# A change to a kernel

A Trainium2 kernel in raw Bass. Each change is traced through the code before it is run; then its result is given, and at the end why.

## The inputs

From the reference program:

~~~python
D_MODEL = 1024
BATCH = 1
SEQ = 256
DEPTH = 2
N_MIXERS = 4
N_META = 16
Q_BLOCK = 128
EPS = 1e-6
POOL_WINDOWS = (2, 4, 8, 16)
N_POOL_GROUPS = len(POOL_WINDOWS)
POOL_GROUP = D_MODEL // N_POOL_GROUPS
N_HEADS = 16
HEAD_DIM = D_MODEL // N_HEADS
MLA_HEADS = 16
MLA_Q_RANK = 384
MLA_KV_RANK = 256
MLA_NOPE = 64
MLA_ROPE = 32
MLA_V = 64
ROPE_THETA = 10000.0
D_FF = ((-(-8 * D_MODEL // 3) + 255) // 256) * 256
DEPTH_2 = 1
GRID_W = 64
CTX_LEN = 256
HEAD_DIM_2 = 64
NA_HEADS = 8
NA_WIDTH = NA_HEADS * HEAD_DIM_2
NA_WIN_H = 8
NA_WIN_W = 16
HY_WIDTH = D_MODEL // 2
HY_ORDER = 2
HY_SHORT = 3
HY_EMB = 33
HY_BANDS = (HY_EMB - 1) // 2
HY_FFN = 64
HY_FAST_DECAY = 0.3
HY_SLOW_DECAY = 1.5
HY_TARGET = 1e-2
HY_FILTER_SCALE = 0.008
HY_PROJ = (HY_ORDER + 1) * HY_WIDTH
FFN_HIDDEN = -(-(8 * D_MODEL) // (3 * 256)) * 256
N_MOD = 6
RMS_EPS = 1e-6
NEG_INF = -1e30
IN_WIDTH = 3 * NA_WIDTH + HY_PROJ + 2 * D_MODEL
_drawn_inputs = setup_inputs
def setup_inputs(seed=0):
    out = dict(first_inputs(seed))
    for name, value in second_inputs(seed + 1).items():
        if name != "x":
            out[name + "_2"] = value
    return out
def setup_inputs(seed=0):
    import zlib
    import numpy as np
    out = dict(_drawn_inputs(seed))
    spreads = {}
    factors = {'norm_mix': 2.685,
     'norm_ffn': 3.273,
     'pool_scale': 3.194,
     'final_norm': 2.719,
     'norm1_g_2': 8.0,
     'norm2_g_2': 31.6,
     'na_rpb_2': 64.0,
     'hy_conv_b_2': 8.0,
     'hy_sin_freq_2': 8.0,
     'final_g_2': 7.871}
    for name, (base, spread) in spreads.items():
        noise = np.random.default_rng([zlib.crc32(name.encode()), seed]).standard_normal(out[name].shape)
        drawn = base * np.exp(spread * noise) if base else spread * noise
        out[name] = __import__('jax').numpy.asarray(drawn.astype(out[name].dtype))
    for name, factor in factors.items():
        out[name] = (out[name] * factor).astype(out[name].dtype)
    return out
~~~

## The kernel

This version passes the check below. Parts that the changes do not touch are left out, as marked.

~~~python
from contextlib import ExitStack
import numpy as np
import concourse.bass as bass
from concourse import mybir
ACT = mybir.ActivationFunctionType
ALU = mybir.AluOpType
F32 = mybir.dt.float32
F32R = mybir.dt.float32r
# ... lines 9 to 14 stand in the diff
        self.sem, self.n, self.at = sem, 0, {}
class Issued:
    def __init__(self, inst):
        self.inst = inst
    def then_inc(self, signal, *moments, by=1):
        signal.n += by
        for m in moments:
            if self.inst is None:
                assert m not in signal.at, m
                signal.at[m] = signal.n
            assert signal.at[m] == signal.n, m
        if self.inst is not None:
            self.inst.then_inc(signal.sem, by)
class Engine:
    def __init__(self, e=None):
        self.e, self.seen, self.loaded = e, {}, None
        self.next_half, self.over, self.spent = 0, set(), 0
    def wait_ge(self, signal, moment):
        if self.e is None:
            return
        value = signal.at[moment]
        if self.seen.get(id(signal), 0) < value:
            self.e.wait_ge(signal.sem, value)
            self.seen[id(signal)] = value
    def table(self, name):
        if self.loaded != name:
            self.loaded = name
            if self.e is not None:
                self.e.preload_act_table_set(name)
    def act(self, out, src, func, **kw):
        return Issued(self.e and self.e.activation(out, src, func, **kw))
    def tt(self, out, a, b, op):
        return Issued(self.e and self.e.tensor_tensor(out, a, b, op))
    def stt(self, out, in0, scalar, in1, op0, op1):
        return Issued(self.e and self.e.scalar_tensor_tensor(out=out, in0=in0, scalar=scalar, in1=in1, op0=op0, op1=op1))
    def ts(self, out, src, s1, s2, op0, op1=None):
        if op1 is None:
# ... lines 52 to 76 left out
D, DT, T1, TR, M0 = 1024, 8, 272, 256, 16
FT = 22
# ... lines 79 to 86 left out
class Stream:
# ... lines 88 to 133 left out
    def slots(self):
        first, last = self.half_of(("gate", 0)), self.half_of(("out", 0))
        order = list(range(6))
        self.slot, self.before, holds = {}, {}, {}
        self.freed5 = None
        for h in range(self.halves):
# ... lines 140 to 146 left out
            if h == 11:
                todo.append(("w3", 0))
            if h == 29:
                todo.append(("w3", 1))
            for x in todo:
                s = order.pop(0)
                order.append(s)
                self.slot[x], self.before[x] = s, holds.get(s)
                holds[s] = x
    def raws(self):
        ahead = {}
        for n in range(1, 9):
            ahead.setdefault(1 + (4 + 2 * n) + 2, []).append(("ada", n))
        for d in range(7):
            ahead.setdefault(23 + (22 * (d + 1) + 15) // 16 + 1, []).append(("ada", 9 + d))
        for j in range(8):
            ahead.setdefault(50 + (2 + 2 * j) + 2, []).append(("ada", 16 + j))
        ahead.setdefault(6, []).append(("w3", 0))
        ahead.setdefault(15, []).append(("w3", 1))
        self.loads = [(("w", 0), 0), (("w", 1), 1), (("w", 2), 2), (("dft0", 0), 0), (("w", 3), 3), (("ada", 0), 4)]
        k = 0
        for c in range(4, self.halves // 2):
            for x in ahead.get(c, []) + [("w", c)]:
                self.loads.append((x, (1, 0, 2)[k % 3]))
                k += 1
        self.raw, self.raw_before, holds = {}, {}, {}
        for x, s in self.loads:
            self.raw[x], self.raw_before[x] = s, holds.get(s)
            holds[s] = x
class Kernel:
    def __init__(self, nc, ins, out):
        self.nc, self.ins, self.out = nc, ins, out
        self.ctx = ExitStack()
        self.S = {n: Signal(self.ctx.enter_context(nc.semaphore(n))) for n in SIGNALS}
        self.W = Stream()
        self.names = 0
        self.kd = nc.dram_tensor("spectra", [2, 128, 2048], F32, kind="Internal").ap()
        self.memory()
    def at(self, name, off, cols, dt=F32, parts=128):
        self.names += 1
# ... lines 187 to 199 stand in the diff
        self.sb_end = nc.sbuf_usable_end - self.sb0
        o = 0
        def put(name, cols, dt=F32, parts=128):
            nonlocal o
            t = self.at(name, o, cols, dt, parts)
            o += 4 * cols
            return t
        self.cst = self.cols = put("cst", 384)
        self.ident = self.cst[:, NCOLS:NCOLS + 128]
        self.identb = put("identb", 128, BF16)
        self.ones = put("ones", 128)
        self.mod = put("mod", 96)
        self.csil = put("csil", DT * 32)
        self.R = [put(f"r{i}", T1) for i in range(2)]
# ... lines 214 to 226 stand in the diff
        put = self.area(self.w0, self.sb_end)
# ... lines 228 to 234 stand in the diff
        self.memory_filters()
        self.memory_sb()
        self.memory_context()
        self.memory_second()
        self.memory_tail()
    def hidden(self, n):
        return (self.at("hh", self.h0, FT * n, F32R), self.at("hl", self.h0 + 4 * FT * n, FT * n, F32R))
    def memory_start(self):
        put = self.area(self.h0, self.w0)
        self.xtok = [put(f"xt{j}", 1024, F32, ROWS[j]) for j in range(3)]
        self.al = [self.at(f"al{j}", self.h0 + 4096 * j, 1024, F32R, ROWS[j]) for j in range(3)]
        self.ah = [put(f"ah{j}", 1024, F32R, ROWS[j]) for j in range(3)]
        self.sqt = [put(f"sqt{j}", 1024, F32, ROWS[j]) for j in range(2)]
        self.band = put("band", 12 * T1, F32R, 96)
        self.H = [self.hidden(T1), self.hidden(TR), self.hidden(TR)]
    def memory_filters(self):
        put = self.area(self.w1, self.w_tail)
        mlp = self.area(self.w1, self.w1 + 16384)
        self.fz = mlp("fz", 384, parts=64)
# ... lines 254 to 260 stand in the diff
        self.tf, self.tg = put("tf", 512), put("tg", 512)
        self.evs, self.odd = [put(f"ev{i}", 512) for i in (0, 1)], put("odd", 512)
    def col(self, name, i=0, n=1):
        c = COLS[name] + i
        return self.cols[:, c:c + n]
    def xs(self, n, t0=0, w=None):
        w = w or n
        return ([self.XH[:, d * n + t0:d * n + t0 + w] for d in range(DT)],
                [self.XL[:, d * n + t0:d * n + t0 + w] for d in range(DT)])
    def x_tile(self, d, t0, n):
        return self.X[:, d * T1 + t0:d * T1 + t0 + n]
    def sync_load(self, D, x):
        kind, n = x
        slot = self.W.raw[x]
        before = self.W.raw_before[x]
        if before is not None:
            b = before[1]
            if before[0] == "w":
                for h in (2 * b, 2 * b + 1):
                    D.wait_ge(self.low_signal(h), ("half", h))
            elif before[0] == "ada":
                D.wait_ge(self.S["ada_p"], ("mm", b))
            elif before[0] == "dft0":
                D.wait_ge(self.S["filt_g"], ("tabs",))
            else:
                D.wait_ge(self.S["w_lo_pool"], ("w3", b))
        if slot == 3:
            D.wait_ge(self.S["pooled"], ("pooled", 7))
        src = {"w": lambda: self.ins["w"][n], "ada": lambda: self.ins["ada"][n], "dft0": lambda: self.ins["dft0"],
               "w3": lambda: self.ins["w3"][n]}[kind]()
        t = self.raw[slot]
        D.dma(t[:, :src.shape[-1]], src).then_inc(self.S[f"raw{slot}"], x, by=16)
    def on_pool(self, h):
        g = self.W.half_of(("gate", 0))
        return h < 2 or (g <= h < g + 16 and (h - g) % 3 == 2)
    def low_signal(self, h):
        return self.S["w_lo_pool" if self.on_pool(h) else "w_lo"]
    def half_spent(self, E, use):
        b = self.W.before[use]
        if b is None:
# ... lines 301 to 305 left out
        else:
            E.wait_ge(self.S["hy_v"], ("ml", 3))
# ... lines 308 to 321 left out
    def casts(self, A, spent):
        W = self.W
        while A.next_half < W.halves:
            b = W.before[("half", A.next_half)]
            if b is not None and not (b[1] < spent if b[0] == "half" else b in A.over):
# ... lines 327 to 331 left out
        s = self.W.slot[use]
        E.wait_ge(self.S["w_hi"], use)
        E.tt(self.wl[s][:, :], src, self.wh[s][:, :].bitcast(F32), ALU.subtract).then_inc(signal, use)
    def rests(self, V, spent, late=False):
        W = self.W
        if late:
            V.spent, spent = spent, V.spent
        V.spent = max(V.spent, spent)
        while V.next_half < W.halves:
            b = W.before[("half", V.next_half)]
            if b is not None and not (b[1] < spent if b[0] == "half" else b in V.over):
                break
            h = V.next_half
            if not self.on_pool(h):
                self.rest(V, ("half", h), self.S["w_lo"])
            V.next_half += 1
    def project(self, P, name, out, xh, xl, tile, lo=0, hi=None):
        W = self.W
        total = W.tiles[name]
        hi = total if hi is None else hi
        for t in range(lo, hi):
            i = W.base[name] + t
            h, c = i // 8, slice(128 * (i % 8), 128 * (i % 8) + 128)
            s = W.slot[("half", h)]
            P.wait_ge(self.low_signal(h), ("half", h))
            if tile is not None:
                P.wait_ge(*tile(t))
            P.mm(out, self.wh[s][:, c], xh[t], t == 0, False)
            P.mm(out, self.wl[s][:, c], xh[t], False, False)
            o = P.mm(out, self.wh[s][:, c], xl[t], False, t == total - 1)
            moments = []
            if i % 8 == 7:
                moments.append(("half", h))
            if t == total - 1:
                moments.append(name)
            if moments:
                o.then_inc(self.S["proj"], *moments)
# ... lines 369 to 381 stand in the diff
        self.mask = area("mask", 136, BF16)
        self.us = [area(f"u{i}", T1) for i in range(4)]
        self.cs = [area(f"c{i}", T1) for i in range(3)]
# ... lines 385 to 399 stand in the diff
        self.VH, self.VL = put("vvh", 2048, F32R), put("vvl", 2048, F32R)
        self.Z, self.G1, self.G2 = put("z", 1024), put("g1", 1024), put("g2", 1024)
        self.cmask, self.skew = put("cmask", 256), [put("skew0", 384)]
        w = self.area(self.w0 + 12 * T1, self.w1)
        self.rope, self.tmp = w("rope", 640), [w(f"tmp{i}", 256) for i in range(3)]
# ... lines 405 to 415 stand in the diff
        self.vhv = self.VH[:, :].rearrange("p (k c) -> p k c", k=4)
        self.vlv = self.VL[:, :].rearrange("p (k c) -> p k c", k=4)
    def memory_tail(self):
        hb = self.area(self.h0, self.w0)
        self.SA, self.SH = hb("sgna", 2048), hb("sghy", 2048)
        self.KS = [hb(f"ks{i}", 2048) for i in range(2)]
        hb("skip", 3072)
        self.ab = [hb("ab0", 512)]
        x = self.area(self.w0 + 12 * T1, self.w1)
        self.ab += [x(f"ab{i}", 512) for i in (1, 2, 3)]
        for i, k in enumerate((5, 11)):
# ... lines 427 to 438 stand in the diff
        self.emptied[bank] = emptied
        return self.ps[bank]
    def next_bank(self, P, name, emptied):
        b = self.banks[self.ring % len(self.banks)]
        self.ring += 1
        self.bank[name] = b
        return self.claim(P, b, emptied)
    def norm_square(self, A, N, d, t0, n, prev, table=None):
        S, x = self.S, self.x_tile(d, t0, n)
        if table:
            A.table(table)
        A.wait_ge(S["x_add"], (N, d))
        if d == 0:
            if prev:
                A.wait_ge(S["norm_p"], ("sum", prev))
            A.act(self.acc[:, :n], x, ACT.Square).then_inc(S["norm_a"], ("sq", N, d))
        else:
            if d > 2:
                A.wait_ge(S["norm_g"], ("acc", N, d - 2))
            A.act(self.sq[d % 2][:, :n], x, ACT.Square).then_inc(S["norm_a"], ("sq", N, d))
    def norm_acc(self, G, N, d, n):
        S = self.S
        G.wait_ge(S["norm_a"], ("sq", N, d))
        if d > 1:
            G.wait_ge(S["norm_g"], ("acc", N, d - 1))
        G.tt(self.acc[:, :n], self.acc[:, :n], self.sq[d % 2][:, :n], ALU.add).then_inc(S["norm_g"], ("acc", N, d))
    def norm_sum(self, P, N, n):
        S = self.S
        ps = self.claim(P, 7, (S["norm_v"], ("u", N)))[:, :n]
        P.wait_ge(S["st_v"], ("ones",))
        P.wait_ge(S["norm_g"], ("acc", N, 6))
        P.mm(ps, self.ones[:, :], self.acc[:, :n], True, False)
        P.wait_ge(S["norm_a"], ("sq", N, 7))
        P.mm(ps, self.ones[:, :], self.sq[1][:, :n], False, True).then_inc(S["norm_p"], ("sum", N))
    def rsqrt_act(self, A, N, ps, n, prev):
        S, (a, b, c) = self.S, self.rt
# ... lines 475 to 482 left out
        S, (a, b, c) = self.S, self.rt
# ... lines 484 to 501 left out
    def add_x(self, V, N, d, t0, n, src, name, scale=None):
        S, x = self.S, self.x_tile(d, t0, n)
        V.wait_ge(S["proj"], name)
        if scale is None:
# ... lines 506 to 509 left out
        S = self.S
# ... lines 511 to 518 left out
        S = self.S
# ... lines 520 to 540 left out
        S, s = self.S, slice(d * T1, (d + 1) * T1)
# ... lines 542 to 545 left out
        S, sm, X = self.S, self.small, self.X
# ... lines 547 to 624 left out
    def start_act(self, A):
        S, sm = self.S, self.small
# ... lines 627 to 666 left out
        def odd(d):
# ... lines 668 to 672 left out
        high(3), high(4), high(5), sq(0), even(0), high(6), sq(1), gained(1), high(7), odd(1), sq(2), even(2)
        A.wait_ge(S["raw0"], ("dft0", 0))
        A.act(self.tb[0][:, :], self.raw[0][:, :512], ACT.Copy).then_inc(S["filt_a"], ("tabs",))
        sq(3), gained(3), sq(4), odd(3), even(4), sq(5), gained(5), sq(6), even(6), odd(5)
        self.one_cast(A)
        sq(7), gained(7), odd(7)
# ... lines 679 to 683 left out
        S = self.S
# ... lines 685 to 711 left out
        S, name = self.S, ("up", L, f, i)
# ... lines 713 to 717 left out
            tile = lambda t: (S["norm_g" if t % 2 else "norm_v"], ("xl", "f0", t))
        self.project(P, name, self.ps[self.bank[name]][:, :n], xh, xl, tile, lo, hi)
    def up_act(self, A, L, n, f, between=None):
        S, (g, u, hf) = self.S, self.fr[f % 2]
# ... lines 722 to 730 left out
    def up_dve(self, V, L, N, R, n, f, between=None):
        S, (g, u, hf) = self.S, self.fr[f % 2]
        if f > 1:
            V.wait_ge(S["ffn_v"], ("hl", L, f - 2))
# ... lines 735 to 751 left out
        V.tt(self.H[L][1][:, s], hf[:, :n], self.H[L][0][:, s].bitcast(F32), ALU.subtract).then_inc(
            S["ffn_v"], ("hl", L, f))
    def down_group(self, P, L, N, n, d):
        S, name = self.S, ("down", L, d)
        b = self.next_bank(P, name, (S["x_add"], (N, d)))
        hh, hl = [[t[:, f * n:(f + 1) * n] for f in range(FT)] for t in self.H[L]]
        self.project(P, name, b[:, :n], hh, hl, lambda f: (S["ffn_v"], ("hl", L, f)))
# ... lines 759 to 788 left out
        S = self.S
# ... lines 790 to 842 left out
        S = self.S
# ... lines 844 to 857 left out
        S = self.S
# ... lines 859 to 866 left out
        S, arg, tt, kk = self.S, self.farg, self.ftt, self.fkk
# ... lines 868 to 887 left out
    def mlp_act(self, A, layer):
        S = self.S
# ... lines 890 to 894 left out
        if layer:
            A.wait_ge(S["filt_a"], ("hid", 1))
            A.act(self.hst[0:64, :], self.hid[:, :], ACT.Copy).then_inc(S["filt_a"], ("hst",))
    def mlp_rest(self, V):
        S = self.S
        V.wait_ge(S["filt_a"], ("hst",))
        V.tt(self.hst[64:128, :], self.hid[:, :], self.hst[0:64, :].bitcast(F32), ALU.subtract).then_inc(
            S["filt_v"], ("hst",))
    def taps_pe(self, P, n, tt):
        S, W = self.S, self.W
        s = W.slot[("w3", n)]
        P.wait_ge(S["filt_v"], ("hst",))
        P.wait_ge(S["w_lo_pool"], ("w3", n))
        for dr in (0, 1):
            bank = self.claim(P, 3 + dr, (S["filt_v"], ("tg" if dr else "tf", n, tt)))
            c = slice(512 * dr, 512 * (dr + 1))
            t = self.hst[:, 128 * tt:128 * (tt + 1)]
# ... lines 912 to 914 left out
    def taps_dve(self, V, n, tt):
        S, dc, c = self.S, self.decay[:, 512 * tt:512 * (tt + 1)], COLS["hy_m"] + tt
        before = (n, 0) if tt else (n - 1, 1)
# ... lines 918 to 923 left out
        V.stt(self.tg[:, :], self.ps[4][:, :], self.cols[:, c:c + 1], dc, ALU.mult, ALU.mult).then_inc(
# ... lines 925 to 930 left out
    def taps_pool(self, G, n, tt):
        S, ev, (hs, hl, ds, dl) = self.S, self.evs[tt], self.hsd
# ... lines 933 to 942 left out
        G.tt(hl[:, s], ev[:, :], hs[:, s].bitcast(F32), ALU.subtract).then_inc(S["filt_g"], ("hl", n, tt))
# ... lines 944 to 946 left out
    def taps_act(self, A, n, tt):
        S, (hs, hl, ds, dl) = self.S, self.hsd
# ... lines 949 to 955 left out
    def spectra_pe(self, P, n, i):
        S = self.S
# ... lines 958 to 960 left out
        for par in (0, 1):
            bank = self.claim(P, 3 + par, (S["filt_a"], ("odd", n, i)) if par else (S["filt_v"], ("sp", n, i, 1)))
# ... lines 963 to 966 left out
    def spectra_act(self, A, n, i):
        S = self.S
# ... lines 969 to 971 left out
        A.act(self.odd[:, :], self.ps[4][:, :], ACT.Copy).then_inc(S["filt_a"], ("odd", n, i))
    def spectra_dve(self, V, n, i):
        S = self.S
        V.wait_ge(S["filt_a"], ("odd", n, i))
        V.wait_ge(S["filt_g"], ("dl", n, 1))
        for m in (0, 1):
            if i:
                V.wait_ge(S[f"st_kd{m}"], ("kd", n, 0))
            V.tt(self.evs[m][:, :], self.ps[3][:, :], self.odd[:, :], ALU.subtract if m else ALU.add).then_inc(
                S["filt_v"], ("sp", n, i, m))
    def spectra_pool(self, G, n, i):
        S = self.S
# ... lines 984 to 988 left out
        S, k = self.S, n % 8
# ... lines 990 to 999 left out
        S = self.S
# ... lines 1001 to 1005 left out
        S = self.S
# ... lines 1007 to 1011 left out
    def ada_dve(self, V, j):
        S, cb = self.S, COLS["b_ada"] + 16 * j
        V.wait_ge(S["ada_p"], ("tr", j))
        for i in (0, 1):
            V.tt(self.mod[:, 48 * i + 16 * j:48 * i + 16 * j + 16].rearrange("p (g t) -> p g t", g=4),
                 self.ps[5][:, :].rearrange("p (t g c) -> p g t c", t=4, g=4)[:, :, :, i:i + 1].rearrange(
                     "p g t o -> p g (t o)"),
                 self.cols[:, cb:cb + 16].rearrange("p (g t) -> p g t", g=4), ALU.add).then_inc(
# ... lines 1020 to 1031 left out
        S, f = self.S, self.vf[p % 2]
# ... lines 1033 to 1042 left out
    def scores_pe(self, P, p, h, qt):
        S = self.S
        (qh, ql), (kh, kl) = self.sq_[p % 2], self.sk_[p % 2]
# ... lines 1046 to 1051 left out
        P.wait_ge(S["sb_v"], ("kl", p))
        P.wait_ge(S["sb_v"], ("ql", p, h))
        P.mm(b[:, :n], qh[:, c], kh[:, :n], True, False)
        P.mm(b[:, :n], qh[:, c], kl[:, :n], False, False)
        P.mm(b[:, :n], ql[:, c], kh[:, :n], False, False)
        P.mm(b[:, c0:w], self.identb[:, :], self.mask[:, :w - c0], False, True).then_inc(S["sb_p"], ("s", p, h, qt))
    def turns_pe(self, P, p, h, qt):
        S, a = self.S, self.as_[2 * h + qt]
        if qt == 0:
            self.claim(P, 5 + h, (S["sb_v"], ("atl", p, h)))
# ... lines 1062 to 1064 left out
        P.wait_ge(S["sb_a"], ("at", p, h, qt))
# ... lines 1066 to 1072 left out
    def out_pe(self, P, p):
        S, out = self.S, self.ps[7][:, 256:512]
        vh, vl, th, tl = self.sv[p % 2]
        tah, tal = self.stail[p % 2]
        P.wait_ge(S["sb_v"], ("vl", p))
        P.wait_ge(S["sb_v"], ("wtl", p, 1))
        P.wait_ge(S["sb_v"], ("ttl", p))
        for h in (0, 1):
            ah, al = self.sat[(2 * p + h) % 3]
            P.wait_ge(S["sb_v"], ("atl", p, h))
            for t in (0, 1):
                c = slice(256, 512) if t == 0 else slice(0, 256)
                w = slice(192 * t + 64 * h, 192 * t + 64 * h + 128)
                P.mm(out, vh[:, w], ah[:, c], h + t == 0, False)
                P.mm(out, vh[:, w], al[:, c], False, False)
                P.mm(out, vl[:, w], ah[:, c], False, False)
# ... lines 1089 to 1092 left out
        S = self.S
# ... lines 1094 to 1153 left out
    def sb_pool(self, G):
        S = self.S
# ... lines 1156 to 1164 left out
        for s in self.sat:
            for t in s:
                G.memset(t[:, 0:128].bitcast(F32), 0.0)
        for s in self.sv:
# ... lines 1169 to 1173 left out
    def sb_act(self, A):
        S, W = self.S, self.W
# ... lines 1176 to 1182 left out
        def kh(p):
# ... lines 1184 to 1186 left out
            A.act(self.sk_[p % 2][0][:, :], self.kf[p % 2][:, :], ACT.Copy).then_inc(S["sb_a"], ("kh", p))
        def vh(p):
            h, _, th, _ = self.sv[p % 2]
# ... lines 1190 to 1194 left out
            A.act(self.pad(h), b[0:120, 0:256].rearrange("p (t k c) -> p t k c", t=2, k=2), ACT.Copy).then_inc(
                S["sb_a"], ("vh", p))
# ... lines 1197 to 1222 left out
        def weights(p, h, qt):
# ... lines 1224 to 1230 left out
            A.act(self.as_[i][:, :w], self.cs[(4 * p + i) % 3][:, :w], ACT.Exp).then_inc(S["sb_a"], ("at", p, h, qt))
        def ath(p, h):
# ... lines 1233 to 1236 left out
            A.act(self.sat[(2 * p + h) % 3][0][:, 128:512], self.ps[5 + h][0:120, 128:512], ACT.Copy).then_inc(
                S["sb_a"], ("ath", p, h))
# ... lines 1239 to 1248 left out
        for p in (0, 1):
            qh(p, 0), qh(p, 1), kh(p)
            self.casts(A, W.spent(("k", p)))
        for p in range(8):
            if p == 7:
                vh(7)
# ... lines 1255 to 1257 left out
            if p < 7:
                vh(p)
# ... lines 1260 to 1270 left out
            ath(p, 0)
            weights(p, 1, 1)
            if p < 6:
                self.casts(A, W.spent(("k", p + 2)))
                kh(p + 2)
            ath(p, 1)
# ... lines 1277 to 1290 left out
    def sb_dve(self, V):
        S, W, R = self.S, self.W, self.R[0]
# ... lines 1293 to 1305 left out
        def kvf(k, p):
            f = (self.kf if k == "k" else self.vf)[p % 2]
            if p > 1:
                V.wait_ge(*((S["sb_v"], ("kl", p - 2)) if k == "k" else (S["sb_p"], ("vt", p - 2))))
# ... lines 1310 to 1312 left out
        def kl(p):
            h, l = self.sk_[p % 2]
            V.wait_ge(S["sb_v"], ("kf", p))
            V.wait_ge(S["sb_a"], ("kh", p))
            V.tt(l[:, :], self.kf[p % 2][:, :], h[:, :].bitcast(F32), ALU.subtract).then_inc(S["sb_v"], ("kl", p))
        def vl(p):
            h, l, th, tl = self.sv[p % 2]
            b = self.ps[self.bank[("vt", p)]]
            V.wait_ge(S["sb_a"], ("wth", p, 1))
            V.tt(self.pad(l), b[0:120, 0:256].rearrange("p (t k c) -> p t k c", t=2, k=2), self.pad(h).bitcast(F32),
                 ALU.subtract).then_inc(S["sb_v"], ("vl", p))
# ... lines 1324 to 1334 left out
        def later(p, h, qt):
            _, c, l = part(p, h, qt)
            k = 4 * p + 2 * h + qt - 3
            if k >= 0:
                V.wait_ge(S["sb_a"], ("at", k // 4, k // 2 % 2, k % 2))
# ... lines 1340 to 1345 left out
        def atl(p, h):
            ah, al = self.sat[(2 * p + h) % 3]
            V.wait_ge(S["sb_a"], ("ath", p, h))
            V.tt(al[:, 128:512], self.ps[5 + h][0:120, 128:512], ah[:, 128:512].bitcast(F32), ALU.subtract).then_inc(
                S["sb_v"], ("atl", p, h))
# ... lines 1351 to 1360 left out
        for p in (0, 1):
            qf(p), kvf("k", p), ql(p, 0), ql(p, 1), kl(p)
# ... lines 1363 to 1365 left out
        for p in range(8):
            if p == 7:
                vl(7)
            soft(p, 0, 0), soft(p, 0, 1), later(p, 0, 0), later(p, 0, 1), kept(p, 0, 0), kept(p, 0, 1)
            if p < 7:
                vl(p)
# ... lines 1372 to 1385 left out
            atl(p, 0)
            if p < 6:
                kl(p + 2)
            if p < 7:
                kvf("v", p + 1)
            atl(p, 1)
# ... lines 1392 to 1402 left out
    def layer1_pe(self, P):
        S = self.S
# ... lines 1405 to 1421 left out
        for d in range(DT):
            self.down_group(P, 1, "x", TR, d)
            if d == 0:
                ps = self.claim(P, 6, (S["norm_v"], ("u", "ctx")))
                P.wait_ge(S["ctx_g"], ("acc", 7))
                P.mm(ps[:, :TR], self.ones[:, :], self.cacc[:, :], True, True).then_inc(S["norm_p"], ("sum", "ctx"))
    def last_sums_pe(self, P):
        S = self.S
        self.norm_sum(P, "x", TR)
        ps = self.claim(P, 5, (S["norm_v"], ("m",)))[:, :TR]
        P.wait_ge(S["norm_g"], ("acc2", 6))
        P.mm(ps, self.ones[:, :], self.acc2[:, :], True, False)
        P.wait_ge(S["norm_a"], ("sq2", 7))
        P.mm(ps, self.ones[:, :], self.sqx[1][:, :], False, True).then_inc(S["norm_p"], ("sum2",))
    def layer1_act(self, A):
        S, W = self.S, self.W
# ... lines 1438 to 1453 left out
    def twice_square(self, A, d):
        S, x = self.S, self.x_tile(d, M0, TR)
        if d > 2:
            A.wait_ge(S["norm_g"], ("acc2", d - 2))
        A.act(self.sqx[d % 2][:, :] if d else self.acc2[:, :], x, ACT.Square, scale=self.col("final", d)).then_inc(
            S["norm_a"], ("sq2", d))
    def ctx_square(self, A, d):
        S = self.S
# ... lines 1462 to 1465 left out
        A.act((self.csq if d else self.cacc)[:, :], self.ctxf[:, TR * d:TR * (d + 1)], ACT.Square).then_inc(
            S["ctx_a"], ("sq", d))
    def ctx_hi(self, A, d):
        S = self.S
        A.wait_ge(S["ada_v"], ("mod", 2, 1))
        A.wait_ge(S["ctx_v"], ("t", d))
        A.act(self.CH[:, TR * d:TR * (d + 1)], self.ctmp[d % 2][:, :], ACT.Identity,
              bias=self.mod[:, 48 + d:49 + d]).then_inc(S["ctx_a"], ("hi", d))
    def ctx_dve(self, V, d):
        S = self.S
        s, t = slice(TR * d, TR * (d + 1)), self.ctmp[d % 2]
# ... lines 1477 to 1480 left out
        V.stt(t[:, :], self.ctxf[:, s], self.small[:, 8 + d:9 + d], self.crc[:, :], ALU.mult, ALU.mult).then_inc(
            S["ctx_v"], ("t", d))
    def ctx_lo(self, V, d):
        S, s = self.S, slice(TR * d, TR * (d + 1))
        V.wait_ge(S["ctx_a"], ("hi", d))
        V.stt(self.CL[:, s], self.ctmp[d % 2][:, :], self.mod[:, 48 + d:49 + d], self.CH[:, s].bitcast(F32), ALU.add,
              ALU.subtract).then_inc(S["ctx_v"], ("lo", d))
    def layer1_dve(self, V):
        S, W = self.S, self.W
# ... lines 1490 to 1494 left out
        self.rsqrt_dve(V, "ctx", self.crc, self.ps[6][:, :TR], TR)
# ... lines 1496 to 1503 left out
        m, R = self.acc2[:, :], self.R[0][:, :TR]
# ... lines 1505 to 1510 left out
        S, m, s = self.S, self.mod, self.small
# ... lines 1512 to 1516 left out
    def layer1_pool(self, G):
        S = self.S
        for d in range(1, 8):
# ... lines 1520 to 1522 left out
            G.tt(self.cacc[:, :], self.cacc[:, :], self.csq[:, :], ALU.add).then_inc(S["ctx_g"], ("acc", d))
        for d in range(1, 7):
            self.norm_acc(G, "x", d, TR)
            G.wait_ge(S["norm_a"], ("sq2", d))
            if d > 1:
                G.wait_ge(S["norm_g"], ("acc2", d - 1))
            G.tt(self.acc2[:, :], self.acc2[:, :], self.sqx[d % 2][:, :], ALU.add).then_inc(S["norm_g"], ("acc2", d))
    def ctx_tiles(self):
        return ([t[:, TR * d:TR * (d + 1)] for d in range(DT)] for t in (self.CH, self.CL))
    def key_ctx_pe(self, P, k):
        S, W = self.S, self.W
        s = W.slot[("half", W.half_of(("nk", k)))]
        b = self.next_bank(P, ("kc", k), (S["na_v"], ("kcl", k)))[:, :TR]
        ch, cl = self.ctx_tiles()
        P.wait_ge(S["w_lo"], ("half", W.half_of(("nk", k))))
        P.wait_ge(S["ctx_v"], ("lo", 7))
        for t in range(8):
            c = slice(128 * t, 128 * (t + 1))
            P.mm(b, self.wh[s][:, c], ch[t], t == 0, False)
            P.mm(b, self.wl[s][:, c], ch[t], False, False)
            o = P.mm(b, self.wh[s][:, c], cl[t], False, t == 7)
# ... lines 1544 to 1549 left out
        S = self.S
# ... lines 1551 to 1557 left out
    def value_pe(self, P, c, side):
        S, W = self.S, self.W
# ... lines 1560 to 1563 left out
        for tt in (0, 1):
            i = 2 * side + tt
            bank = self.claim(P, 3 + i, (S["na_v"], ("vl", i))) if c == 0 else self.ps[3 + i]
# ... lines 1567 to 1586 left out
        S, t = self.S, self.tmp[3 + c % 2]
# ... lines 1588 to 1592 left out
        S, kk = self.S, 4 * p + 2 * h + qt
# ... lines 1594 to 1605 left out
    def na_turn(self, P, p, h, qt):
        S, kk, hd = self.S, 4 * p + 2 * h + qt, 2 * p + h
        if qt == 0:
            self.claim(P, 5, (S["na_v"], ("atl", hd, 0)))
            self.claim(P, 6, (S["na_v"], ("atl", hd, 1)))
# ... lines 1611 to 1615 left out
    def na_av(self, P, hd):
        S = self.S
        out = self.claim(P, 7, (S["na_v"], ("ol", hd)))[0:64, 0:256]
        vc = slice(64 * hd, 64 * (hd + 1))
        P.wait_ge(S["na_v"], ("vl", 3))
        for i in (0, 1):
            ah, al = self.nat[(2 * hd + i) % 3]
            P.wait_ge(S["na_v"], ("atl", hd, i))
# ... lines 1624 to 1673 left out
    def second_act(self, A):
        S, W = self.S, self.W
# ... lines 1676 to 1696 left out
        def vh(i):
            A.wait_ge(*((S["proj"], ("half", first + 7)) if i == 1 else (S["na_p"], ("v", i))))
            A.act(self.vhv[:, i, :], self.ps[3 + i][:, :], ACT.Copy).then_inc(S["na_a"], ("vh", i))
# ... lines 1700 to 1737 left out
        def ath(hd, i):
# ... lines 1739 to 1743 left out
            A.act(self.nat[(2 * hd + i) % 3][0][:, :], self.ps[5 + i][:, :], ACT.Copy).then_inc(
                S["na_a"], ("ath", hd, i))
        def oh(hd):
            p, h = hd // 2, hd % 2
            A.wait_ge(S["na_p"], ("av", hd))
            A.act(self.NH[64 * h:64 * h + 64, 256 * p:256 * (p + 1)], self.ps[7][0:64, 0:256], ACT.Copy).then_inc(
# ... lines 1750 to 1752 left out
        self.rsqrt_act(A, "x2", self.acc2[:, :], TR, "x")
# ... lines 1754 to 1764 left out
        vh(2), vh(3), vh(0), vh(1)
        self.casts(A, first + 8)
        for p in range(4):
            qf(p), quh(p, 0), quh(p, 1)
            self.casts(A, W.spent(("nq", p)))
            if p:
# ... lines 1771 to 1773 left out
                ath(2 * p - 1, 0), ath(2 * p - 1, 1)
# ... lines 1775 to 1789 left out
            ath(2 * p, 0), ath(2 * p, 1)
# ... lines 1791 to 1794 left out
        ath(7, 0), ath(7, 1)
        self.gate_act(A, 1)
        oh(7)
    def second_dve(self, V):
        S, W, X = self.S, self.W, self.X
# ... lines 1800 to 1841 left out
        def vl(i):
            V.wait_ge(S["na_a"], ("vh", i))
            V.tt(self.vlv[:, i, :], self.ps[3 + i][:, :], self.vhv[:, i, :].bitcast(F32), ALU.subtract).then_inc(
                S["na_v"], ("vl", i))
# ... lines 1846 to 1879 left out
        def atl(hd, i):
            ah, al = self.nat[(2 * hd + i) % 3]
            V.wait_ge(S["na_a"], ("ath", hd, i))
            V.tt(al[:, :], self.ps[5 + i][:, :], ah[:, :].bitcast(F32), ALU.subtract).then_inc(
                S["na_v"], ("atl", hd, i))
        def ol(hd):
            s, c = slice(64 * (hd % 2), 64 * (hd % 2) + 64), slice(256 * (hd // 2), 256 * (hd // 2 + 1))
            V.wait_ge(S["na_a"], ("oh", hd))
            V.tt(self.NL[s, c], self.ps[7][0:64, 0:256], self.NH[s, c].bitcast(F32), ALU.subtract).then_inc(
# ... lines 1889 to 1893 left out
        self.rsqrt_dve(V, "x2", self.R[1], self.acc2[:, :], TR)
# ... lines 1895 to 1909 left out
        vl(2), vl(3), vl(0), vl(1)
        self.rests(V, first + 8)
        for p in range(4):
# ... lines 1913 to 1919 left out
            if p:
                atl(2 * p - 1, 0), atl(2 * p - 1, 1)
# ... lines 1922 to 1932 left out
            atl(2 * p, 0), atl(2 * p, 1), shares(4 * p + 2)
# ... lines 1934 to 1936 left out
        ol(6), atl(7, 0), atl(7, 1)
        self.rests(V, W.spent(("gate", 1)))
        ol(7)
    def second_pool(self, G):
        S = self.S
# ... lines 1942 to 1944 left out
        for hd in (0, 1):
            G.dma(self.skew[hd][:, :], self.ins["rpb"][hd]).then_inc(S[f"ld_skew{hd}"], ("head", hd), by=16)
# ... lines 1947 to 1952 left out
        for kk in range(16):
# ... lines 1954 to 1957 left out
            G.tt(self.BB[kk % 3][:, 0:256], self.skew[hd % 2][:, go:go + 256], self.cmask[:, :], ALU.add).then_inc(
                S["na_g"], ("b", kk))
            if kk % 2 and hd < 6:
                G.wait_ge(S["na_g"], ("b", kk))
                G.dma(self.skew[hd % 2][:, :], self.ins["rpb"][hd + 2]).then_inc(
# ... lines 1963 to 1979 left out
    def z_hi(self, A, n, half):
        S = self.S
# ... lines 1982 to 1986 left out
        A.act(self.zv(self.ZS[half][0]), self.z_part(half), ACT.Copy).then_inc(S["hy_a"], ("zh", n, half))
    def z_lo(self, V, n, half):
        S = self.S
        if n:
            V.wait_ge(S["hy_v"], ("z1", half))
        V.wait_ge(S["hy_a"], ("zh", n, half))
        zh, zl = self.ZS[half]
        V.tt(self.zv(zl), self.z_part(half), self.zv(zh).bitcast(F32), ALU.subtract).then_inc(
            S["hy_v"], ("zl", n, half))
    def z_next(self, V, half):
        S = self.S
# ... lines 1998 to 2008 left out
    def fwd_pe(self, P, n, half):
        S = self.S
        zh, zl = self.ZS[half]
        P.wait_ge(S["hy_v"], ("tabs",))
        P.wait_ge(S["hy_v"], ("zl", n, half))
        for par in (0, 1):
# ... lines 2015 to 2017 left out
            for i in (0, 1):
                w = slice(256 * i + 128 * par, 256 * i + 128 * (par + 1))
                out = bank[:, 256 * i:256 * (i + 1)]
                P.mm(out, self.FH[:, w], zh[:, zc], True, False)
                P.mm(out, self.FL[:, w], zh[:, zc], False, False)
                o = P.mm(out, self.FH[:, w], zl[:, zc], False, True)
            o.then_inc(S["hy_p"], ("fwd", n, half, par))
    def fwd_act(self, A, n, half):
        S = self.S
# ... lines 2027 to 2036 left out
        S = self.S
# ... lines 2038 to 2055 left out
        S = self.S
# ... lines 2057 to 2067 left out
        S = self.S
# ... lines 2069 to 2081 left out
        S = self.S
# ... lines 2083 to 2092 left out
        S = self.S
# ... lines 2094 to 2106 left out
        S = self.S
# ... lines 2108 to 2112 left out
        S, t = self.S, self.ab[(4, 2)[half]]
# ... lines 2114 to 2121 left out
        S, t, c = self.S, self.ab[(5, 3)[half]], slice(512 * half, 512 * (half + 1))
# ... lines 2123 to 2128 left out
        S, c = self.S, slice(512 * half, 512 * (half + 1))
# ... lines 2130 to 2132 left out
        S, c = self.S, slice(512 * half, 512 * (half + 1))
# ... lines 2134 to 2139 left out
    def nao_pe(self, P, d):
        b = self.next_bank(P, ("nao", d), (self.S["hy_v"], ("mna", d)))
        self.project(P, ("nao", d), b[:, :TR], self.four(self.NH), self.four(self.NL),
# ... lines 2143 to 2147 left out
    def out_proj_pe(self, P, d, lo=0, hi=None):
        if lo == 0:
            self.next_bank(P, ("out", d), (self.S["x_add"], ("mod", d)))
        self.project(P, ("out", d), self.ps[self.bank[("out", d)]][:, :TR], self.four(self.MH), self.four(self.ML),
                     lambda t: (self.S["hy_v"], ("ml", t)), lo, hi)
# ... lines 2153 to 2184 left out
    def tail_act(self, A):
        S, W = self.S, self.W
# ... lines 2187 to 2220 left out
        for d in range(DT):
# ... lines 2222 to 2226 left out
            A.act(self.MH[:, s], self.ab[(4 + d) % 8][:, :256], ACT.Copy).then_inc(S["hy_a"], ("mh", d))
# ... lines 2228 to 2235 left out
    def tail_dve(self, V):
        S, W = self.S, self.W
# ... lines 2238 to 2277 left out
        def lower(d):
            s = slice(256 * d, 256 * (d + 1))
            V.wait_ge(S["hy_a"], ("mh", d))
            V.tt(self.ML[:, s], self.ab[(4 + d) % 8][:, :256], self.MH[:, s].bitcast(F32), ALU.subtract).then_inc(
                S["hy_v"], ("ml", d))
# ... lines 2283 to 2300 left out
        S, W = self.S, self.W
# ... lines 2302 to 2353 left out
        S, W = self.S, self.W
# ... lines 2355 to 2378 left out
    def last_dve(self, V):
        S, W, R, n = self.S, self.W, self.R[1], TR
        for f in range(FT):
            g, u, hf = self.fr[f % 2]
            for i, (t, key) in enumerate(((g, "g"), (u, "u"))):
                if f > 1:
                    V.wait_ge(S["ffn_v"], ("hl", 2, f - 2))
# ... lines 2386 to 2398 left out
            V.tt(self.H[2][1][:, s], hf[:, :n], self.H[2][0][:, s].bitcast(F32), ALU.subtract).then_inc(
                S["ffn_v"], ("hl", 2, f))
# ... lines 2401 to 2409 left out
        S, x = self.S, self.x_tile(d, M0, TR)
# ... lines 2411 to 2419 left out
        S = self.S
# ... lines 2421 to 2427 left out
    def sync_program(self, D):
        S = self.S
# ... lines 2430 to 2434 left out
        for x, slot in self.W.loads[3:]:
# ... lines 2436 to 2440 left out
            if x == ("w", 58):
                D.wait_ge(S["proj"], ("sbo", 7))
                D.dma(self.ctxf[:, :], self.ins["ctx"]).then_inc(S["ld_ctx"], ("load",), by=16)
# ... lines 2444 to 2490 left out
def tables(w1, w2):
# ... lines 2492 to 2498 left out
    d["fz"] = np.concatenate([np.pad(z.T, ((0, 31), (0, 0))), np.pad(w1, ((0, 31), (0, 0))), w2], 1)
# ... lines 2500 to 2523 left out
def lay_out(a):
# ... lines 2525 to 2528 left out
    cols = [col8(f("norm_mix")[0]), col8(f("norm_mix")[1]), col8(f("norm_ffn")[0]), col8(f("norm_ffn")[1]),
# ... lines 2530 to 2539 left out
    d["cst"] = np.concatenate(cols + [np.eye(128, dtype=np.float32), np.tile(ratio, (128, 1))], 1)
# ... lines 2541 to 2548 left out
    w.append(ffn_chunks(f("ffn_w_gate")[0], f("ffn_w_up")[0], f("ffn_w_down")[0]))
# ... lines 2550 to 2554 left out
    order.append(v[7])
    w.append(chunks(np.concatenate(order)))
    w.append(chunks(flat_tiles(f("sb_w_o")[0])))
    w.append(ffn_chunks(f("ffn_w_gate")[1], f("ffn_w_up")[1], f("ffn_w_down")[1]))
    wi = f("w_in_2")[0]
    t = tiles(wi)
    w.append(chunks(t[4:8].reshape(-1, 128, 128)))
    w.append(wi[:, 1024:1536].reshape(2, 4, 128, 512).transpose(0, 2, 1, 3).reshape(2, 128, 2048))
# ... lines 2563 to 2565 left out
    w.append(chunks(np.concatenate(order)))
    w.append(chunks(t[24:40].reshape(-1, 128, 128)))
    w += [chunks(flat_tiles(f(n)[0])) for n in ("w_na_o_2", "w_hy_o_2")]
    w.append(chunks(flat_tiles(f("w_out_2")[0])))
    w.append(ffn_chunks(f("ffn_w1_2")[0], f("ffn_w3_2")[0], f("ffn_w2_2")[0]))
# ... lines 2571 to 2577 left out
    skew = np.stack([pad[:, :, 63 - cq:127 - cq] for cq in range(64)], 1)
    d["rpb"] = np.concatenate([skew[:, :, 5:11], skew[:, :, 4:10]], 1).reshape(8, 128, 384)
# ... lines 2580 to 2595 left out
~~~

## The check

Each version is built for the chip and then run in the instruction-level simulator with its race detector on. The run must end, and the outputs must be finite and agree with the reference within bounds. A version can fail by a data race, a semaphore race, a deadlock, NaN or inf, wrong values, a read of memory that it has not written, or a refusal by the build. The simulator fills memory that was never written with NaN and refuses most reads of bytes that still belong to an earlier tile. The race detector takes semaphore waits and drains, with what follows from them, as order. Queue order serves between TensorE's matmuls and transposes, except in the row-tile case below; on another engine it does not order a compute instruction's write after an earlier compute instruction's read, whatever the distance. It also counts as data races, when nothing orders them, two engines on one PSUM bank and 32-partition quadrant, reads included; two matmuls from different row tiles of one tiling mode into one bank and quadrant; and two Pool instructions in which different Q7 cores both read or both write the same 16 partitions, the cores being counted from each operand's start partition. A wait on an engine's compute instruction covers its earlier compute instructions. Most reads of SBUF or PSUM bytes last written under another tensor's name are refused, padding included.

## Change 1, to the kernel above

~~~diff
--- before.py
+++ after.py
@@ -9,6 +9,7 @@
 BF16 = mybir.dt.bfloat16
 LNEXP, SILU, EXPT = "natural_log_exp_and_others", "silu_and_others", "exp_and_others"
 WARM = 20
+STILL, MOVING = 0, 1
 TWO_PI = 6.283185307179586
 class Signal:
     def __init__(self, sem):
@@ -187,13 +188,18 @@
         return self.nc.alloc_sbuf_tensor_at(f"{name}_{self.names}", [parts, cols], dt, offset=self.sb0 + off)
     def area(self, start, end):
         o = start
-        def put(name, cols, dt=F32, parts=128):
+        def put(name, cols, dt=F32, parts=128, line=None):
             nonlocal o
+            if line is not None:
+                o = self.line(o, line)
             t = self.at(name, o, cols, dt, parts)
             o += 4 * cols
             assert o <= end, (name, o, end)
             return t
         return put
+    def line(self, off, odd):
+        a = (self.sb0 + off + 63) // 64
+        return 64 * (a + (a % 2 != odd)) - self.sb0
     def memory(self):
         nc = self.nc
         self.sb0 = (nc.sbuf_base + 31) // 32 * 32
@@ -214,13 +220,14 @@
         self.rt = [put(f"rt{i}", T1) for i in range(3)]
         self.small = put("small", 128)
         self.X = put("x", DT * T1)
+        o = self.line(o, MOVING)
         self.XH = put("xh", DT * T1, F32R)
         self.XL = put("xl", DT * T1, F32R)
         self.raw = [put(f"raw{i}", 2048) for i in range(3)]
-        self.wh_off = o
+        self.wh_off = o = self.line(o, STILL)
         self.wh = [put(f"wh{i}", 1024, F32R) for i in range(6)]
         self.wl = [put(f"wl{i}", 1024, F32R) for i in range(6)]
-        self.h0 = o
+        self.h0 = o = self.line(o, MOVING)
         self.w0 = o + 2 * FT * T1 * 4
         self.raw += [self.at(f"spare{i}", self.h0 + 4 * T1 * (11 + FT * i), 2048) for i in (0, 1)]
         self.ps = [self.ctx.enter_context(nc.psum_tensor(f"ps{i}", [128, 512], F32)) for i in range(8)]
@@ -228,7 +235,7 @@
         self.sq = [put(f"sq{i}", T1) for i in range(2)]
         self.acc = put("acc", T1)
         self.fr = [tuple(put(f"f{n}{i}", T1) for n in "guh") for i in range(2)]
-        self.w1 = self.w0 + 9 * 4 * T1
+        self.w1 = self.line(self.w0 + 9 * 4 * T1, STILL)
         self.w_tail = (self.sb_end - 2048) // 32 * 32
         self.adat = self.at("adat", self.w_tail, 512)
         self.memory_start()
@@ -254,7 +261,7 @@
         self.farg, self.ftt, self.fkk = [mlp(n, 256, parts=64) for n in ("arg", "tt", "kk")]
         self.hid = mlp("hid", 256, parts=64)
         self.hsd = [put(f"hsd{i}", 1024, F32R) for i in range(4)]
-        self.hst = put("hst", 256, F32R)
+        self.hst = put("hst", 256, F32R, line=MOVING)
         self.tb = [put(f"tb{n}", 512, F32R) for n in "hl"]
         self.decay = put("decay", 1024)
         self.bb = put("bb", 512, parts=1)
@@ -369,13 +376,13 @@
     def memory_sb(self):
         put = self.area(self.h0, self.w0)
         self.OH, self.OL = put("oh", 8 * TR, F32R), put("ol", 8 * TR, F32R)
-        self.sat = [(put(f"ath{i}", 512, F32R, 120), put(f"atl{i}", 512, F32R, 120)) for i in range(3)]
+        self.sat = [(put(f"ath{i}", 512, F32R, 120, STILL), put(f"atl{i}", 512, F32R, 120)) for i in range(3)]
         self.stail = [(put(f"tth{i}", TR, F32R, 64), put(f"ttl{i}", TR, F32R, 64)) for i in range(2)]
-        self.sv = [(put(f"vh{i}", 384, F32R, 120), put(f"vl{i}", 384, F32R, 120),
+        self.sv = [(put(f"vh{i}", 384, F32R, 120, MOVING), put(f"vl{i}", 384, F32R, 120),
                     put(f"wth{i}", 128, F32R, 64), put(f"wtl{i}", 128, F32R, 64)) for i in range(2)]
         area = self.area(self.w1, self.sb_end)
         self.sq_ = [(area(f"qh{i}", 2 * TR, F32R), area(f"ql{i}", 2 * TR, F32R)) for i in range(2)]
-        self.sk_ = [(area(f"kh{i}", T1, F32R), area(f"kl{i}", T1, F32R)) for i in range(2)]
+        self.sk_ = [[area(f"k{n}{i}", T1, F32R, line=MOVING) for n in "hl"] for i in range(2)]
         self.qf = [area(f"qf{i}", TR) for i in range(2)]
         self.kf = [area(f"kf{i}", T1) for i in range(2)]
         self.vf = [area(f"vf{i}", T1) for i in range(2)]
@@ -385,15 +392,13 @@
         self.ls = [area(f"l{i}", T1) for i in range(3)]
         self.as_ = [area(f"a{i}", T1) for i in range(4)]
     def memory_context(self):
-        self.CH = self.at("ch", self.w1, 2048, F32R)
-        self.CL = self.at("cl", self.w1 + 8192, 2048, F32R)
-        self.cacc, self.csq = self.at("cacc", self.w1 + 16384, TR), self.at("csq", self.w1 + 17408, TR)
-        self.crc = self.at("crc", self.w1 + 18432, TR)
-        self.ctmp = [self.at(f"ctmp{i}", self.w1 + 19456 + 1024 * i, TR) for i in range(2)]
-        self.ctxf = self.at("ctxf", self.w1 + 21504, 2048)
-        extra = self.area(self.w1 + 29696, self.w_tail)
-        self.acc2 = extra("acc2", TR)
-        self.sqx = [extra(f"sqx{i}", TR) for i in (0, 1)]
+        put = self.area(self.line(self.w1, MOVING), self.w_tail)
+        self.CH, self.CL = put("ch", 2048, F32R), put("cl", 2048, F32R)
+        self.cacc, self.csq, self.crc = [put(n, TR) for n in ("cacc", "csq", "crc")]
+        self.ctmp = [put(f"ctmp{i}", TR) for i in range(2)]
+        self.ctxf = put("ctxf", 2048)
+        self.acc2 = put("acc2", TR)
+        self.sqx = [put(f"sqx{i}", TR) for i in (0, 1)]
     def memory_second(self):
         put = self.area(self.h0, self.w0)
         self.KH, self.KL = put("kkh", 2048, F32R), put("kkl", 2048, F32R)
@@ -405,11 +410,12 @@
         w = self.area(self.w1, self.sb_end)
         self.nat = [(w(f"nath{i}", 512, F32R), w(f"natl{i}", 512, F32R)) for i in range(2)]
         self.QQ = [tuple(w(f"q{n}{i}", 256, F32R) for n in ("uh", "ul", "rh", "rl")) for i in range(2)]
+        w("gap", 32)
         self.nat.append((w("nath2", 512, F32R), w("natl2", 512, F32R)))
         self.SS = [w(f"s{i}", 512) for i in range(3)]
         self.BB = [w(f"b{i}", 512) for i in range(3)]
-        self.skew.append(w("skew1", 384))
-        self.NH, self.NL = w("onh", 1024, F32R), w("onl", 1024, F32R)
+        self.skew.append(w("skew1", 384, line=MOVING))
+        self.NH, self.NL = w("onh", 1024, F32R, line=MOVING), w("onl", 1024, F32R)
         self.tmp += [w(f"tmp{i}", 256) for i in (3, 4)]
         self.khv = self.KH[:, :].rearrange("p (k c) -> p k c", k=4)
         self.klv = self.KL[:, :].rearrange("p (k c) -> p k c", k=4)
@@ -427,12 +433,13 @@
             self.ab += [self.at(f"ab{4 + 2 * i + j}", self.wh_off + 4096 * k + 2048 * j, 512) for j in (0, 1)]
         wa = self.area(self.w1, self.sb_end)
         self.FH, self.FL, self.GH, self.GL = [wa(f"t{i}", 512, F32R) for i in range(4)]
-        self.ZS = [(wa(f"zh{i}", 512, F32R), wa(f"zl{i}", 512, F32R)) for i in range(2)]
+        self.ZS = [(wa(f"zh{i}", 512, F32R, line=MOVING), wa(f"zl{i}", 512, F32R)) for i in range(2)]
         self.YS = [(wa(f"yh{i}", 1024, F32R), wa(f"yl{i}", 1024, F32R)) for i in range(2)]
         self.dft1 = self.at("dft1", self.wh_off + 4096 * 5, 1024)
         self.YH = self.at("hyh", self.h0 + 16384, 1024, F32R)
         self.YL = self.at("hyl", self.h0 + 20480, 1024, F32R)
-        self.MH, self.ML = self.at("mh", self.w1, 2048, F32R), self.at("ml", self.w1 + 8192, 2048, F32R)
+        put = self.area(self.line(self.w1, MOVING), self.sb_end)
+        self.MH, self.ML = put("mh", 2048, F32R), put("ml", 2048, F32R)
     def claim(self, P, bank, emptied):
         if self.emptied[bank] is not None:
             P.wait_ge(*self.emptied[bank])
~~~

### Trace

1. The hunks, in order.
- `STILL, MOVING = 0, 1`: two constants.
- `area`/`line`: `put` gains `line=None`; `line` returns an offset whose absolute address is a multiple of 64 with a chosen line parity.
- `memory`: `XH`, `wh_off` and `h0` move to chosen lines; later `w1` does too.
- Filters: `hst` moves to a MOVING line.
- `memory_sb`: `sat`, `sv` and every `sk_` tensor are aligned; `sk_` holds lists instead of tuples.
- `memory_context`: fixed offsets become one running area that starts at a MOVING line.
- `memory_second`: a 32-column `gap`, plus aligned `skew1` and `NH`.
- `memory_tail`: `ZS` aligned; `MH`/`ML` start at a MOVING line.
No semaphore, wait, bank or instruction changes. Only addresses change.

2. Is the Python sound? `put` closes over `self` of `area`, so `self.line(o, line)` resolves, and `line is not None` lets STILL = 0 through. `put(f"ath{i}", 512, F32R, 120, STILL)` puts 120 in `parts` and STILL in `line`. `self.wh_off = o = self.line(o, STILL)` rebinds the `o` that the nested `put` of `memory` shares, so the next `put` continues from it. `h, l = self.sk_[p % 2]` unpacks a list equally well. Every address stays a multiple of 32 or better, which meets the Trainium skill's SBUF rule that an operand starts at a multiple of its element size.

3. Global offsets, taking `sb0` as a multiple of 128. The names up to `small` sum to 9920; `X` ends at 18624, line 291, already odd. `XH`, `XL` and three raws end at 60608, line 947; STILL gives 60672. Twelve 4096-byte tiles end at 109824, line 1716; MOVING gives `h0` = 109888. `w0` = 109888 + 47872 = 157760. Adding 9792 gives 167552, line 2618, even, so `w1` has no pad. Old `w1` was 167424. Another `sb0` adds less than 128 at the first alignment; the later parities are then fixed. The `raw` spares, `dft1`, `ab4` and later are taken from `h0` and `wh_off`, so they move along.

4. Space in `memory_second`, the fullest area, relative to `w1`: nat 8192, QQ to 16384, gap to 16512, nat2 to 20608, SS to 26752, BB to 32896 (line 514, even, so +64) 32960, `skew1` to 34496 (line 539, odd, no pad), NH and NL to 42688, tmp3 and tmp4 to 44736. The end is 167552 + 44736 = 212288. The SBUF page's SBUF-size section of the Trainium skill gives about 208 KiB usable, about 212,800, leaving about 500. The old end was 211968. The exact base is not printed, so a small doubt stays; the total growth is at most about 450 bytes. The other areas end far lower: filters at 37952, sb near 34976, context at 32832, tail at 32832.

5. Area `h0..w0`, 47872 bytes. OH and OL to 16384; `ath0` needs an even line after an odd `h0`, so 16448; three pairs of 4096 end at 28736; `stail` to 32832; `vh0` to MOVING 32896; two groups of 4096 end at 41088. It fits. These bytes belonged to `H[0]`, all of it read by `down_group`, whose last group reads every `f`. The waits in front of the `sb_pool` memsets are left out. A 64-byte shift stays inside `H[0]`, so a wait for the last down group covers it.

6. Do context and second now clash in new places? CH is 64..8256 and CL 8256..16448. nat0 and nat1 are 0..8192 and QQ 8192..16384. So QQ[0]'s first 64 bytes now lie over CH, where before they lay only over CL. Can `quh` write before CH is read? The action order in `second_act` is `vh(2), vh(3), vh(0), vh(1)`, then `qf(p), quh(p, 0)`. `vh` waits on `("v", i)` or on the half that ends the value projection, so ScalarE has waited on the projections of both sides before any QQ write of its own. Keys precede them on TensorE, whose order the check accepts and whose matmuls complete in order. That closes it.

7. nat2 is 16512..20608. The gap exists because CL ends at 16448, so nat2 does not reach into CL. It lies over cacc, csq, crc, ctmp0 (19520..20544) and now 64 bytes of ctmp1. `ctx_lo` is ctmp1's last reader. TensorE waits on `P.wait_ge(S["ctx_v"], ("lo", 7))` before the context keys, and natl2 comes only after the values and scores. It is ordered.

8. BB[1] is 28800..30848; acc2 is 29760..30784, sqx0 starts at 30784. BB[1] now takes the first 64 bytes of sqx0, which it did not touch before. sqx is read by `norm_acc2` on Pool and the `sum2` matmul; acc2, already under BB[1], is used later than that, since `layer1_dve` makes `m` in it and `rsqrt_act(A, "x2", self.acc2...)` still uses it. Whatever lets BB[1] overwrite acc2 safely comes after sqx's last read. The wait lines are left out. `skew1` at 32960 is clear of the context end 32832, so its early DMA meets nothing there.

9. tmp3 and tmp4 may reach over `adat` at `w_tail`. The last ada chunk is issued ahead of `w` chunk 68, and chunks from about 59 on feed layer 1's FFN, so adat is finished long before `second_*`.

10. Second against tail. ZS is 8256..16448: zl0 (10304..12352) now covers 64 bytes of QQ[1], which pair p = 3 still uses. Could zl0 be written early? `z_lo` waits on `("zh", n, half)`; `z_hi` runs on ScalarE. Its call site is not printed, but likely it comes behind the last scores, which read QQ. With that order, all QQ reads are past. YS 16448..32832 lies inside gap, nat2, SS and BB, and its writers need the forward transforms that come after this.

11. MH is 64..8256, ML 8256..16448. ML covers exactly ZS, as before. MH now shifts over FH, FL, GH and GL by 64 bytes, so MH tile 1 touches FL and tile 3 touches GH. MH is the mixed result, which needs the output projection of all of YH, so every inverse transform has already read GH and GL. Had MH stayed at `w1`, ML would have been off from ZS; it does not.

12. Filters against sb: hst onwards shifts 64, sb shifts by up to 256. `hst` at 16448 stays above the MLP scratch, whose area ends at 16384, so writes to that scratch do not touch it. `a2` now reaches 33888 and touches 32 bytes of `ev1` (from 33856), whereas before it touched only `ev0`. Both evs are stored in the same spectra steps, and attention weights come layer 0's down groups and several projections later.

13. Are there reads under another name? Every tensor keeps its size and its writers; pads and `gap` are never read. The `sat` and `sv` zeroing goes through the same tensor objects, so it moves with them.

14. Weighing: no certain fault was found. The remaining risks are the unseen waits behind 64-byte overlaps (zl0 over QQ[1], BB[1] over sqx0) and the space limit with about 500 bytes spare. The riskiest new access is `quh`'s write of QQ[0] over CH's tail, closed by `vh(2), vh(3), vh(0), vh(1)` in front of `quh`. The forecast is a pass.

Verdict before the run: it passes the check (chance of passing: 87 in 100).

### Result

The version passed the check. It also gave the right result on a Trainium2 chip.

## Why change 1 passed

A near version failed with a data race:

~~~text
RaceCondition: Single-core race (core 0)
WRITE(skew1_172_220) without proper synchronization with prior op WRITE(sqx1_138_186) which is Activation instruction #599, but this WRITE is only synchronized with Activation instructions through #594. The current op is SDMA packets on SWDGE queue 0 (qPoolDynamic) engines 0,1,2,3,4,5,6,7,8,9,10,11,12,13,14,15 (#18 on engine 0).
Prior Instruction I-10296 : ACT Activation wait:S[norm_g]>=32 out=[dt.float32@sqx1_138_186_set:[[256, 128], [1, 256]]] in=[dt.float32@x_12_60_set+1920:[[2176, 128], [1, 256]], 0, dt.float32@cst_1_49_set+47:[[384, 128], [1, 1]], 0] func=ActivationFunctionType.Square  update:S[norm_a]++1
[cut]
~~~

From that version to this one:

~~~diff
--- before.py
+++ after.py
@@ -411,8 +411,9 @@
         self.nat = [(w(f"nath{i}", 512, F32R), w(f"natl{i}", 512, F32R)) for i in range(2)]
         self.QQ = [tuple(w(f"q{n}{i}", 256, F32R) for n in ("uh", "ul", "rh", "rl")) for i in range(2)]
+        w("gap", 32)
         self.nat.append((w("nath2", 512, F32R), w("natl2", 512, F32R)))
         self.SS = [w(f"s{i}", 512) for i in range(3)]
         self.BB = [w(f"b{i}", 512) for i in range(3)]
-        self.skew.append(w("skew1", 384))
+        self.skew.append(w("skew1", 384, line=MOVING))
         self.NH, self.NL = w("onh", 1024, F32R, line=MOVING), w("onl", 1024, F32R)
         self.tmp += [w(f"tmp{i}", 256) for i in (3, 4)]
~~~

The easiest place to break is the early DMA `G.dma(self.skew[hd][:, :], self.ins["rpb"][hd])` into `skew1`. `layer1_pool` runs `for d in range(1, 7)`, so its printed waits reach `("sq2", 6)`. The square for d = 7 is awaited by TensorE, in `last_sums_pe`.

The near version's message names that square. Its input is `x_12_60_set+1920`, and 7·272 + 16 = 1920. It writes `sqx1`, while the DMA is ordered only through Activation #594, not #599.

With `w1` on an even line, `put = self.area(self.line(self.w1, MOVING), self.w_tail)` starts the context at +64, so `sqx1` is 31808..32832. Without the gap and the alignment, `BB` ends at 32768 and `skew1` starts there: 64 shared bytes.

Here `w("gap", 32)` brings `BB` to 32896 and `line=MOVING` puts `skew1` at 32960. By address, either line alone clears `sqx1`: 32896, or 32832, exactly its end (not run). In the earlier passing kernel `sqx1` ended at 32768, where `skew1` began.

The deciding rule comes from the message and the terms of the check: a DMA write over bytes of an Activation write needs a wait or an explicit drain that covers that write. The addresses come from the code.

The trace in hindsight. The forecast was right. Step 8 decided it: `skew1` at 32960 against a context end of 32832, both recounted as correct. It did not say that the unawaited d = 7 square makes this distance necessary.

Step 8's "`norm_acc2` on Pool" is false: no such routine is printed, and the addition stands in `layer1_pool`.

Step 5's "64-byte shift" holds for `sat` and `stail` only: `sv` moves by 128, from 32768 to 32896, still inside `H[0]`.

Step 6 rests on a TensorE order of keys and values that is not printed. Step 9's "about 59" is a guess that the printed code does not bear out: the base in `50 + (2 + 2 * j) + 2` of `raws` points to layer 1's FFN starting at chunk 50, which leaves the step's conclusion as it was. Step 8's `BB[1]` over `sqx0` and step 10's place of `z_hi` also rest on left-out lines. The pass settles those overlaps for the check, and the build settles the space doubt. The end of 212288 recounts.

To carry over. When alignment shifts two areas that share bytes by different amounts, recompute where each early DMA destination begins against the end of the older tensors. Then check that the issuing engine has waited for their last access, not only for the iterations it takes part in.
